# A change to a kernel

A Trainium2 kernel in Tile. Each change is traced through the code before it is run; then its result is given, and at the end why.

## The inputs

From the reference program:

~~~python
D_MODEL = 1024
BATCH = 1
SEQ = 256
DEPTH = 2
HEAD_DIM = 64
ROPE_THETA = 10000.0
GRID_W = 64
Q_BLOCK = 128
EPS = 1e-6
NEG_INF = -1e30
DA_HEADS = 4
GQ_HEADS = 8
GQ_KV = 2
DIL_GROUPS = ((128, 1), (512, 4), (2048, 16))
DIL_HEADS = 8
WIN_BLOCK = 64
NA_HEADS = 8
NA_ROWS = 8
NA_COLS = 16
NA_QC = 16
NA_KC_BLK = NA_QC + NA_COLS
N_BRANCH = 4
BRANCH_W = 512
D_FF = 2816
CONV_W = 3
A_QK = DA_HEADS * 2 * HEAD_DIM
A_V = DA_HEADS * 2 * HEAD_DIM
B_Q = GQ_HEADS * HEAD_DIM
B_KV = GQ_KV * HEAD_DIM
C_QKV = len(DIL_GROUPS) * DIL_HEADS * HEAD_DIM
D_QKV = NA_HEADS * HEAD_DIM
GATE_W = N_BRANCH * D_MODEL
PART_SIZES = (A_QK, A_QK, A_V, B_Q, B_KV, B_KV, C_QKV, C_QKV, C_QKV, D_QKV, D_QKV, D_QKV, GATE_W)
N_IN = sum(PART_SIZES)
kernel_name = 'hybrid_gated_mixer_encoder'
_drawn_inputs = setup_inputs
def setup_inputs(seed: int = 0) -> dict:
    key = jax.random.key(seed)
    ks = jax.random.split(key, 16)
    def nrm(k, shape, scale):
        return jax.random.normal(k, shape, jnp.float32) * scale
    return {
        'x': nrm(ks[0], (BATCH, SEQ, D_MODEL), 1.0),
        'norm1_g': 1.0 + nrm(ks[1], (DEPTH, D_MODEL), 0.02),
        'w_in': nrm(ks[2], (DEPTH, D_MODEL, N_IN), D_MODEL ** -0.5),
        'qk_g': 1.0 + nrm(ks[3], (DEPTH, N_BRANCH, 2, HEAD_DIM), 0.02),
        'lam': nrm(ks[4], (DEPTH, 4, HEAD_DIM), 0.1),
        'subln_g': 1.0 + nrm(ks[5], (DEPTH, 2 * HEAD_DIM), 0.02),
        'rpb': nrm(ks[6], (DEPTH, NA_HEADS, 2 * NA_ROWS - 1, 2 * NA_COLS - 1), 0.1),
        'w_branch': nrm(ks[7], (DEPTH, N_BRANCH, BRANCH_W, D_MODEL), BRANCH_W ** -0.5),
        'w_out': nrm(ks[8], (DEPTH, D_MODEL, D_MODEL), D_MODEL ** -0.5),
        'norm2_g': 1.0 + nrm(ks[9], (DEPTH, D_MODEL), 0.02),
        'w_up': nrm(ks[10], (DEPTH, D_MODEL, 2 * D_FF), D_MODEL ** -0.5),
        'conv_w': nrm(ks[11], (DEPTH, CONV_W, 2 * D_FF), CONV_W ** -0.5),
        'conv_b': nrm(ks[12], (DEPTH, 2 * D_FF), 0.02),
        'w_down': nrm(ks[13], (DEPTH, D_FF, D_MODEL), D_FF ** -0.5),
    }
def setup_inputs(seed=0):
    import zlib
    import numpy as np
    out = dict(_drawn_inputs(seed))
    spreads = {}
    factors = {'qk_g': 3.715, 'subln_g': 4.483, 'rpb': 4.034, 'norm2_g': 2.8, 'conv_b': 2.818}
    for name, (base, spread) in spreads.items():
        noise = np.random.default_rng([zlib.crc32(name.encode()), seed]).standard_normal(out[name].shape)
        drawn = base * np.exp(spread * noise) if base else spread * noise
        out[name] = jnp.asarray(drawn.astype(out[name].dtype))
    for name, factor in factors.items():
        out[name] = (out[name] * factor).astype(out[name].dtype)
    return out
~~~

## The kernel

This version passes the check below. Parts that the changes do not touch are left out, as marked.

~~~python
import math
from contextlib import ExitStack
import numpy as np
import concourse.bass as bass
import concourse.tile as tile
from concourse import mybir
from concourse.masks import make_identity
F32 = mybir.dt.float32
F32R = mybir.dt.float32r
AF = mybir.ActivationFunctionType
ALU = mybir.AluOpType
AX = mybir.AxisListType
DM = 1024
S = 256
DEPTH = 2
HD = 64
DFF = 2816
N_IN = 12544
EPS = 1e-6
BIG = 1e30
AQ, AK, AV, BQ, BKV, CQ, CK, CV, DQ, DK, DV, GATES = (
    0, 512, 1024, 1536, 2048, 2304, 3840, 5376, 6912, 7424, 7936, 8448)
MA, MB, MC, MD = range(4)
LOAD_AHEAD = 3
def constants():
# ... lines 26 to 28 left out
    def angles(pos, dim):
        inv = np.float32(10000.0) ** (-(np.arange(0, dim, 2, dtype=np.float32) / np.float32(dim)))
        return (pos.astype(np.float32)[..., None] * inv.astype(np.float32)).astype(np.float32)
    def half_split(a):
        c, s = np.cos(a), np.sin(a)
        return np.concatenate([c, c], -1), np.concatenate([-s, s], -1)
# ... lines 35 to 39 left out
    rope[:, 1, 1] = np.concatenate([sr, sc], -1)
    p = np.arange(128)
    cb = 2 * np.arange(2)[None] + p[:, None] // 64
    c = 16 * cb + p[:, None] // 4 % 4 * 4 + p[:, None] // 16 % 4
    kc = np.clip(16 * cb - 8, 0, 32)[..., None] + np.arange(32)
    start = np.clip(c - 8, 0, 48)[..., None]
    maskd = np.where((kc >= start) & (kc < start + 16), 0.0, BIG).astype(np.float32)
    maskc = np.zeros((128, 2, 384), np.float32)
    cls = p // 4 % 4
    same = np.where(cls[:, None] == cls[None, :64], 0.0, BIG)
    for a in range(2):
        maskc[:, a, :256] = np.where(np.abs(tile_tok[:, a][:, None] - tok[None]) <= 64, 0.0, BIG)
        maskc[:64, a, 320:] = same[:64]
        maskc[64:, a, 256:320] = same[64:]
    perm = np.zeros((128, 128), np.float32)
    perm[64 * (p // 64) + 16 * (3 - p % 4) + 15 - (4 * (p // 4 % 4) + p // 16 % 4), p] = 1.0
    return np.concatenate([rope.reshape(128, -1), maskd.reshape(128, -1), perm], 1), maskc
def half(a, t):
    return a[..., t * 128:(t + 1) * 128]
def four(p):
    return p.rearrange("p (k n) -> p k n", k=4)
ORDER = "qD kB kD qB kA vD qA vA gD0 kC1 kC0 qC1 bD0 gD1 vC0 qC0 qC2 bD1 kC2 vC1 vC2 gB0 bB0 gB1 bB1 gA0 bA0 gA1 bA1 gC0 bC0 gC1 bC1"
UNITS = {MD: (11, 0.85), MB: (9.75, 1.1), MA: (22.75, 1.1), MC: (37.5, 0.8)}
class Trunk:
    def __init__(self, tc, ctx, d):
        self.tc, self.nc, self.d = tc, tc.nc, d
        pool = lambda name, bufs, **kw: ctx.enter_context(tc.tile_pool(name=name, bufs=bufs, **kw))
        self.cp = pool("consts", 1)
        self.wp = pool("weights", 5)
        self.ap = pool("acts", 1)
        self.tp = pool("temps", 2)
        self.pp = pool("psum", 1, space=bass.MemoryType.PSUM)
        self.n = 0
        self.pairs = set()
        self.hold = {}
        self.late = set()
        self.jobs = []
        self.sched = {}
    def name(self, s):
        self.n += 1
        return f"{s}_{self.n}"
    def sb(self, pool, tag, shape, dt=F32, bufs=None):
        kw = {} if bufs is None else {"bufs": bufs}
        return pool.tile(shape, dt, tag=tag, name=self.name(tag), **kw)
    def t4(self, shape, dt=F32):
        return self.sb(self.ap, "t4", shape, dt, bufs=16)
    def ps(self, tag, shape=(128, 512)):
        bufs = {"mm": 4, "s": 1, "tp": 2, "o": 1}[tag]
        return self.pp.tile(list(shape), F32, tag=tag, name=self.name(tag), bufs=bufs)
    def small(self, tag, cols, bufs=4):
        return self.sb(self.tp, "sm_" + tag, [128, cols], F32, bufs=bufs)
    def setup(self):
        nc, d = self.nc, self.d
        self.x = self.cp.tile([128, 2, DM], F32, tag="x", name="x")
        self.ident = self.cp.tile([128, 128], F32, tag="ident", name="ident")
        make_identity(nc, self.ident)
        self.mhalf = self.cp.tile([128, 8], F32, tag="mhalf", name="mhalf")
        nc.gpsimd.memset(self.mhalf, -0.5)
        self.cst = self.cp.tile([128, 704], F32, tag="cst", name="cst")
        self.maskc = self.cp.tile([128, 2, 384], F32, tag="maskc", name="maskc")
        self.rope = self.cst[:, :512].rearrange("p (m c t d) -> p m c t d", m=2, c=2, t=2)
        self.maskd = self.cst[:, 512:576].rearrange("p (t k) -> p t k", t=2)
        self.perm = self.cst[:, 576:]
        self.hTh = self.cp.tile([128, 8, S], F32R, tag="hTh", name="hTh")
        self.hTl = self.cp.tile([128, 8, S], F32R, tag="hTl", name="hTl")
        self.tab = self.cp.tile([128, 3, 2, 2, 2, 64], F32, tag="tab", name="tab")
        self.dtab = self.cp.tile([128, 64], F32, tag="dtab", name="dtab")
        self.cwT = self.cp.tile([128, 4, 44], F32, tag="cwT", name="cwT")
    def late_setup(self):
        nc, d = self.nc, self.d
        nc.sync.dma_start(self.cst, d["cst"])
        nc.sync.dma_start(self.maskc, d["maskc"])
    def dram(self, name, offset, ap):
        t = self.d[name]
        return bass.AP(t.tensor, offset, ap)
    def rows(self, name, u, c0, n):
        return self.dram(name, u * DM + c0, [[4 * DM, 16], [64 * DM, 4], [1, n]])
    def load_g(self, l, which):
        g = self.t4([128, DM])
        self.nc.sync.dma_start(g, self.dram(which, l * DM, [[0, 128], [1, DM]]))
        return g
    def rsqrt_mean(self, dst, ss, n):
        nc = self.nc
        nc.gpsimd.tensor_scalar(dst, ss, EPS, None, op0=ALU.add)
        nc.gpsimd.tensor_tensor(dst, dst, self.mhalf[:, :n], ALU.pow)
    def prologue(self, l):
        nc = self.nc
        qkg = self.sb(self.tp, "qn", [128, 512], F32, bufs=3).rearrange("p (m k d) -> p m k d", m=4, k=2)
        nc.sync.dma_start(qkg, self.dram("qk_g", l * 512, [[0, 128], [1, 512]]))
        lam = self.sb(self.tp, "t2", [128, 512], F32, bufs=1)[:, :256].rearrange("p (a d) -> p a d", a=4)
        nc.sync.dma_start(lam, self.dram("lam", l * 256, [[0, 128], [1, 256]]))
        self.sg = self.sb(self.cp, "sg", [128, 1], F32, bufs=2)
        nc.sync.dma_start(self.sg, self.dram("subln_g", l * 128, [[1, 128], [1, 1]]))
        self.lambda_init = 0.8 - 0.6 * math.exp(-0.3 * l)
# ... lines 134 to 148 left out
        nc.vector.scalar_tensor_tensor(self.dtab, qkg[:, MD, 0, :], -0.125, qkg[:, MD, 1, :], op0=ALU.mult, op1=ALU.mult)
        pr = self.sb(self.tp, "lamp", [128, 2, 64], F32, bufs=1)
        lv = lam.rearrange("p (a b) d -> p a b d", b=2)
        nc.vector.tensor_tensor(pr, lv[:, :, 0, :], lv[:, :, 1, :], ALU.mult)
        s2 = self.small("lam", 2, 2)
        nc.vector.tensor_reduce(s2, pr, AX.X, ALU.add)
        nc.scalar.activation(s2, s2, AF.Exp)
        self.neglam = self.sb(self.cp, "neglam", [128, 1], F32, bufs=2)
        nc.vector.tensor_tensor(self.neglam, s2[:, 1:2], s2[:, 0:1], ALU.subtract)
        nc.vector.tensor_scalar(self.neglam, self.neglam, -self.lambda_init, None, op0=ALU.add)
        nc.vector.tensor_scalar(self.sg, self.sg, 1.0 - self.lambda_init, None, op0=ALU.mult)
    def bias_loads(self, l):
        self.braw = []
        for t in range(2):
            raw = self.t4([128, 8, 125])
            for s in range(2):
                cb = 2 * t + s
                off = l * 3720 + 124 + min(max(16 * cb - 8, 0), 32) - 16 * cb
                for r in range(4):
                    self.nc.sync.dma_start(raw[64 * s + 16 * r:64 * s + 16 * r + 16],
                                           self.dram("rpb", off + 31 * r, [[1, 16], [465, 8], [1, 125]]))
            self.braw.append(raw)
    def neigh_bias(self, slots=None):
        self.G = self.sb(self.ap, "G", [128, 2048], F32, bufs=1)
        self.dbias = self.G.rearrange("p (t h k) -> p t h k", t=2, h=8)
        for i in range(4):
            t, h = i // 2, 4 * (i % 2)
            p = self.ps(("s", "tp", "tp", "o")[i])
            self.nc.tensor.matmul(p[:, :500], self.perm, self.braw[t][:, h:h + 4, :], start=True, stop=True)
            if slots is None:
                self.bias_out(p, t, h)
            else:
                self.at(slots + i, 2, lambda p=p, t=t, h=h: self.bias_out(p, t, h, (self.last_split,)))
    def bias_out(self, p, t, h, after=None):
        base, mb = p[:], self.maskd[:, t, :]
        mk = bass.AP(mb.tensor, mb.offset, [mb.ap[0], (0, 4), (4, 8), (1, 4)])
        for j in range(4):
            rows = bass.AP(base.tensor, base.offset + 125 * j, [base.ap[0], (31, 4), (4, 8), (1, 4)])
            out = self.dbias[:, t, h + j, :].rearrange("p (u c r) -> p r c u", u=4, c=8)
            with self.behind(after):
                self.nc.vector.tensor_tensor(out, mk, rows, ALU.subtract)
    def conv_params(self, l):
        nc = self.nc
        raw = self.t4([44, 4, 128])
        nc.sync.dma_start(raw[:, 0:3, :], self.dram("conv_w", l * 3 * 2 * DFF, [[128, 44], [2 * DFF, 3], [1, 128]]))
        nc.sync.dma_start(raw[:, 3, :], self.dram("conv_b", l * 2 * DFF, [[128, 44], [1, 128]]))
        self.cwraw = raw
    def conv_transpose(self):
        p = self.ps("tp")
        for j in range(4):
            self.nc.tensor.transpose(p[:, j * 44:(j + 1) * 44], self.cwraw[:, j, :], self.ident[:44, :44])
        self.nc.vector.tensor_copy(self.cwT, p[:, :176].rearrange("p (j c) -> p j c", j=4))
    def add_jobs(self, *jobs):
        self.jobs.extend(jobs)
    def load(self, j):
        if j >= len(self.jobs):
            return
        job = self.jobs[j]
        job["w"] = self.sb(self.wp, "w", [128, 2048], F32, bufs=3)
        for dst, src in job["src"](job["w"][:]):
            self.nc.sync.dma_start(dst, src)
    def split(self, i):
        j, c = divmod(i, 2)
        if j >= len(self.jobs):
            return
        job = self.jobs[j]
        hi = self.sb(self.wp, "hi", [128, 1024], F32R, bufs=5)
        lo = self.sb(self.wp, "lo", [128, 1024], F32R, bufs=5)
        w = job["w"][:, c * 1024:(c + 1) * 1024]
        self.nc.scalar.copy(hi, w)
        self.last_split = self.nc.vector.tensor_tensor(lo, w, hi[:].bitcast(F32), ALU.subtract).ins
        job.setdefault("hl", []).append((hi, lo))
    def at(self, j, q, fn):
        self.sched.setdefault((j, q), []).append(fn)
    def fat(self, s, fn):
        j = math.floor(s)
        self.at(j, int((s - j) * 4), fn)
# ... lines 226 to 254 left out
    def behind(self, last):
        stack = ExitStack()
        for i in last or ():
            stack.enter_context(self.tc.issue_after(i))
        return stack
    def mm3(self, out, xh, xl, wh, wl, first, last, stationary_w=False):
        mm = self.nc.tensor.matmul
        if stationary_w:
            mm(out, wh, xh, start=first, stop=False)
            mm(out, wl, xh, start=False, stop=False)
            mm(out, wh, xl, start=False, stop=last)
        else:
            mm(out, xh, wh, start=first, stop=False)
            mm(out, xh, wl, start=False, stop=False)
            mm(out, xl, wh, start=False, stop=last)
    def tok_block(self, src, xs, kt0, nkt, tot, out, cols, tile_major=False, local=False):
        steps = [(k, t) for k in range(nkt) for t in range(2)]
        if tile_major:
            steps = [(k, t) for t in range(2) for k in range(nkt)]
        per = len(steps) // 4
        nh = nkt // 2
        def mm(hl, q):
            xh, xl = xs()
            o = out()
            hv, lv = ([hl[h][i].rearrange("p (k n) -> p k n", k=nh) for h in range(len(hl))] for i in range(2))
            todo = steps[q * per:(q + 1) * per]
            if tile_major and isinstance(o[1], tuple) and q >= 2:
                todo = [(k, 1) for k in range(nkt)]
            for k, t in todo:
                kt = kt0 + k
                kx = k if local else kt
                h, lo = hv[k // nh], lv[k // nh]
                parts = [(o[t], 0, cols)] if not isinstance(o[t], tuple) else [(o[t][i], i * cols // 2, cols // 2) for i in range(2)]
                if tile_major and len(parts) == 2:
                    parts = [parts[q - 2]]
                for p, c0, cn in parts:
                    self.mm3(p[:, :cn], half(xh[:, kx, :], t), half(xl[:, kx, :], t), h[:, k % nh, c0:c0 + cn], lo[:, k % nh, c0:c0 + cn], kt == 0, kt == tot - 1)
        return {"src": src, "mm": mm}
    def wsrc(self, name, base, ld, row0, nkt, col0, cols):
        def src(w):
            return [(w.rearrange("p (k n) -> p k n", k=nkt),
                     self.dram(name, base + row0 * ld + col0, [[ld, 128], [128 * ld, nkt], [1, cols]]))]
        return src
    def in_block(self, l, col0, tile_major=False):
        cell = {}
        def out():
            if "o" not in cell:
                cell["o"] = [self.ps("mm"), self.ps("mm")]
            return cell["o"]
        xs = lambda: (self.hTh, self.hTl)
        for h in range(2):
            self.add_jobs(self.tok_block(self.wsrc("w_in", l * DM * N_IN, N_IN, h * 512, 4, col0, 512),
                                         xs, h * 4, 4, 8, out, 512, tile_major=tile_major))
        return cell
    def norm_vec(self, t, g, ss, n):
        nc = self.nc
        rs = self.small("nr", 1)
        nc.vector.tensor_scalar(rs, ss[:, 0:1], ss[:, 1:2], EPS, op0=ALU.add, op1=ALU.add)
        if n == 3:
            nc.vector.tensor_tensor(rs, rs, ss[:, 2:3], ALU.add)
        nc.gpsimd.tensor_tensor(rs, rs, self.mhalf[:, :1], ALU.pow)
        xn = self.t4([128, DM])
        for i in range(2):
            s = slice(i * 512, (i + 1) * 512)
            nc.vector.scalar_tensor_tensor(xn[:, s], self.x[:, t, s], rs[:, 0:1], g[i] if isinstance(g, list) else g[:, s], op0=ALU.mult, op1=ALU.mult)
        return xn
    def norm_tr(self, t, xn, by_token=False):
        for i in range(2):
            p = self.ps("mm")
            for k in range(4):
                self.last_tr = self.nc.tensor.transpose(p[:, k * 128:(k + 1) * 128], xn[:, i * 512 + k * 128:i * 512 + (k + 1) * 128], self.ident).ins
            hl = [a[:, i * 4:i * 4 + 4, :] for a in (self.hTh, self.hTl)]
            if not by_token:
                last = self.evac_split([(four(p), *(half(a, t) for a in hl))])
                continue
            pv = p.rearrange("p (k u c r) -> p u k c r", k=4, u=2, c=16)
# ... lines 331 to 333 left out
    def evac_split(self, parts, scale=None):
        nc = self.nc
        for p, h, lo in parts:
            i0 = nc.scalar.copy(h, p) if scale is None else nc.scalar.activation(h, p, AF.Copy, scale=scale)
        for p, h, lo in parts:
            if scale is None:
                i1 = nc.vector.tensor_tensor(lo, p, h.bitcast(F32), ALU.subtract)
            else:
                i1 = nc.vector.scalar_tensor_tensor(lo, p, scale, h.bitcast(F32), op0=ALU.mult, op1=ALU.subtract)
        return i0.ins, i1.ins
    def sumsq(self, t, cols, ss, i, vector=False):
        junk = self.sb(self.tp, "sq", [128, 512], F32, bufs=1)
        if vector:
            xs = self.x[:, t, cols]
            self.nc.vector.tensor_tensor_reduce(junk[:, :cols.stop - cols.start], xs, xs, 1.0 / DM, 0.0, ALU.mult, ALU.add, ss[:, i:i + 1])
            return
        self.nc.scalar.activation(junk[:, :cols.stop - cols.start], self.x[:, t, cols], AF.Square, scale=1.0 / 32.0,
                                  accum_out=ss[:, i:i + 1])
    def qk_vec(self, p, t, m, k, nh, res):
        nc = self.nc
        w = nh * 64
        sq = self.sb(self.tp, "sq", [128, 512], F32, bufs=1)
        nc.scalar.activation(sq[:, :w], p[:, :w], AF.Square, scale=0.125)
        rs = self.small("qr", 8)
        hv = lambda a: a.rearrange("p (h d) -> p h d", d=64)
        nc.vector.tensor_reduce(rs[:, :nh], hv(sq[:, :w]), AX.X, ALU.add)
        self.rsqrt_mean(rs[:, :nh], rs[:, :nh], nh)
        qn = self.sb(self.tp, "qn", [128, 512], F32, bufs=3)
        nc.vector.tensor_tensor(hv(qn[:, :w]), hv(p[:, :w]), rs[:, :nh].unsqueeze(2).to_broadcast([128, nh, 64]), ALU.mult)
        if m == MD:
# ... lines 364 to 366 left out
        else:
            t2 = self.sb(self.tp, "t2", [128, 512], F32, bufs=1)
            hw = 16 if m == MB else 32
            rv = lambda a: a.rearrange("p (h b w) -> p h b w", b=2, w=hw)
            tv = lambda a: a.rearrange("p (a b w) -> p a b w", b=2, w=hw)
            na = 64 // (2 * hw)
            for a in range(na):
                for b in range(2):
                    o = t2[:, :w].rearrange("p (h a b w) -> p h a b w", a=na, b=2, w=hw)[:, :, a, b, :]
                    i = qn[:, :w].rearrange("p (h a b w) -> p h a b w", a=na, b=2, w=hw)[:, :, a, 1 - b, :]
                    sv = tv(self.tab[:, m, k, 1, t, :])[:, a, b, :]
                    nc.vector.tensor_tensor(o, i, sv.unsqueeze(1).to_broadcast([128, nh, hw]), ALU.mult)
            nc.vector.tensor_tensor(hv(qn[:, :w]), hv(qn[:, :w]),
                                    self.tab[:, m, k, 0, t, :].unsqueeze(1).to_broadcast([128, nh, 64]), ALU.mult)
            nc.vector.tensor_tensor(qn[:, :w], qn[:, :w], t2[:, :w], ALU.add)
        res[t] = qn
    def head_transpose(self, qn):
        p = self.ps("tp")
        for i in range(4):
            self.nc.tensor.transpose(p[:, i * 128:(i + 1) * 128], qn[:, i * 128:(i + 1) * 128], self.ident)
        return p
    def qk_transpose(self, res, t, dst, m, k):
        nc = self.nc
        qn = res[t]
        if m == MB and k == 1:
            p = self.ps("tp")
            dup = self.sb(self.tp, "t2", [128, 512], F32, bufs=1)
            src = qn[:, :128].rearrange("p (g d) -> p g d", g=2).unsqueeze(2).to_broadcast([128, 2, 2, 64])
            nc.vector.tensor_copy(dup[:, :256].rearrange("p (g r d) -> p g r d", g=2, r=2), src)
            for i in range(2):
                nc.tensor.transpose(p[:, i * 128:(i + 1) * 128], dup[:, i * 128:(i + 1) * 128], self.ident)
            self.evac_split([(p[:, :256].rearrange("p (k n) -> p k n", k=2), half(dst[:, 0], t), half(dst[:, 1], t))])
            return
        p = self.head_transpose(qn)
        if m == MD and k == 0:
            src = p.rearrange("p (k u c j) -> p u k c j", k=4, u=2, c=4)
            out = dst.rearrange("p k (c u j) -> p u k c j", c=4, u=4)
            for u in range(2):
                nc.scalar.copy(out[:, 2 * t + u], src[:, u])
            return
        nc.scalar.copy(dst[:, :, t * 128:(t + 1) * 128], p.rearrange("p (k n) -> p k n", k=4))
    def unit(self, u):
        return {"S": lambda: self.score(u), "T": lambda: self.transp(u), "V": lambda: self.pv(u)}
    def dense_score(self, out, st, h, t):
        mm = self.nc.tensor.matmul
        q = half(st["qs"][h % 2][:, h // 2], t)
        if "ks" not in st:
            for i in range(2):
                mm(out, q, st["kT"][0][:, i, h // 4, :], start=i == 0, stop=i == 1)
            return
        r = slice(64 * (h % 2), 64 * (h % 2) + 64)
        mm(out, q, st["ks"][h % 2][:, h // 2, :], start=True, stop=False)
        mm(out, q[r], st["ks"][2][r, h // 2, :], start=False, stop=True)
    def score(self, u):
        nc = self.nc
        m, t = u["m"], u["t"]
        st = u["st"]
        p = self.ps("s")
        e = self.sb(self.tp, "e", [128, 512], F32, bufs=3)
        u["e"] = e
        if "sums" not in st:
            st["sums"] = {}
        if t not in st["sums"]:
            st["sums"][t] = self.small("sums", 8)
        sums = st["sums"][t]
        if m == MC:
            h = u["h"]
            pr, r = h // 2, slice(64 * (h % 2), 64 * (h % 2) + 64)
            self.dense_score(p[:, :256], st, h, t)
            for b in range(2):
                bs = slice(t * 128 + 64 * b, t * 128 + 64 * b + 64)
                for g in (1, 2):
                    c0 = 256 + 64 * ((g - 1) if b == 0 else (2 - g))
                    nc.tensor.matmul(p[64 * b:64 * b + 64, c0:c0 + 64], st["qT"][g][r, pr, bs], st["kT"][g][r, pr, bs], start=True, stop=True)
            mn = self.small("mn", 4)
            nc.vector.tensor_tensor_reduce(e[:, :384], p[:, :384], self.maskc[:, t, :], 1.0, 3e38, ALU.add, ALU.min, mn[:, 0:1])
            nc.scalar.activation(e[:, :384], e[:, :384], AF.Exp, scale=-1.0, bias=mn[:, 0:1], accum_out=sums[:, h:h + 1])
            return
        if m == MD:
            mn = self.small("mn", 4)
            heads = [2 * i + u["k"] for i in range(4)]
            r = slice(64 * u["k"], 64 * u["k"] + 64)
            for i, h in enumerate(heads):
                kv = st["kT"][0][r, h // 2, :].rearrange("p (u x) -> p u x", u=4)
                for s in range(2):
                    cb = 2 * t + s
                    c0 = min(max(16 * cb - 8, 0), 32)
                    nc.tensor.matmul(p[64 * s:64 * s + 64, i * 128:(i + 1) * 128], st["qT"][0][r, h // 2, 64 * cb:64 * cb + 64],
                                     kv[:, :, c0:c0 + 32], start=True, stop=True)
            for i, h in enumerate(heads):
                s = slice(i * 128, (i + 1) * 128)
                nc.vector.tensor_tensor_reduce(e[:, s], p[:, s], self.dbias[:, t, h, :], 1.0, 3e38, ALU.add, ALU.min, mn[:, i:i + 1])
                nc.scalar.activation(e[:, s], e[:, s], AF.Exp, scale=-1.0, bias=mn[:, i:i + 1], accum_out=sums[:, h:h + 1])
            return
        k = u["k"]
        h0 = 4 * (k // 2) + k % 2
        heads = (h0, h0 + 2)
        for i, h in enumerate(heads):
            self.dense_score(p[:, i * 256:(i + 1) * 256], st, h, t)
        mn = self.small("mn", 4)
        nc.vector.tensor_reduce(mn[:, :2], p.rearrange("p (c k) -> p c k", c=2), AX.X, ALU.max, negate=True)
        for i, h in enumerate(heads):
            s = slice(i * 256, (i + 1) * 256)
            c = 2 * k + i if m == MB else h
            nc.scalar.activation(e[:, s], p[:, s], AF.Exp, bias=mn[:, i:i + 1], accum_out=sums[:, c:c + 1])
        if m == MA and k % 2 == 1:
# ... lines 473 to 477 left out
            for i in range(2):
                s = slice(i * 256, (i + 1) * 256)
                nc.vector.scalar_tensor_tensor(e[:, s], e[:, s], cf[:, 2 + i:3 + i], e0[:, s], op0=ALU.mult, op1=ALU.add)
        if m == MB:
            r = self.small("cf", 4)
            nc.vector.reciprocal(r[:, :2], sums[:, 2 * k:2 * k + 2])
            for i in range(2):
                s = slice(i * 256, (i + 1) * 256)
                nc.scalar.activation(e[:, s], e[:, s], AF.Copy, scale=r[:, i:i + 1])
        st["prev"] = e
    def transp(self, u):
# ... lines 489 to 492 left out
        p = self.ps("tp")
# ... lines 494 to 496 left out
        if u["m"] == MB:
            u["pt"] = [self.sb(self.tp, "pt", [128, 512], F32R, bufs=4) for i in range(2)]
            self.evac_split([(p, *u["pt"])])
            return
        pt = self.sb(self.tp, "pt", [128, 512], F32, bufs=4)
        nc.vector.tensor_copy(pt[:, :n * 128], p[:, :n * 128])
        u["pt"] = pt
    def pv(self, u):
# ... lines 505 to 507 left out
        m, t, st, pt = u["m"], u["t"], u["st"], u["pt"]
# ... lines 509 to 514 left out
        if m == MC:
            h = u["h"]
            s = slice(h * 64, (h + 1) * 64)
            for i in range(2):
                nc.tensor.matmul(o[:, s], blk(i), v[0][:, i, s], start=i == 0, stop=False)
            for b in range(2):
                nc.tensor.matmul(o[64 * b:64 * b + 64, s], blk(2)[:, 64 * b:64 * b + 64], v[1 + b][:, t, s], start=False, stop=True)
        elif m == MD:
            for i in range(4):
                h = 2 * i + u["k"]
                hs = slice(h * 64, (h + 1) * 64)
                for s in range(2):
                    nc.tensor.matmul(o[64 * s:64 * s + 64, hs], blk(i)[:, 64 * s:64 * s + 64], v[1 + t][:, s, hs], start=True, stop=True)
        elif m == MA:
            for c in range(2):
                h = u["k"] - 1 + c
                s = slice(h * 128, (h + 1) * 128)
                for i in range(2):
                    nc.tensor.matmul(o[:, s], blk(2 * c + i), v[0][:, i, s], start=i == 0, stop=i == 1)
        else:
            g, par = u["k"] // 2, u["k"] % 2
            ph, pl = (a.rearrange("p (i k q) -> p k i q", i=2, k=2) for a in pt)
            for i in range(2):
                vh, vl = (v[:, j, i, g * 64:g * 64 + 64] for j in range(2))
                self.mm3(o[:64, par * 256:(par + 1) * 256], ph[:, i], pl[:, i], vh, vl, i == 0, i == 1, stationary_w=True)
            if par:
                self.o_over_q(st, o, slice(2 * g, 2 * g + 2), t * 128, 128)
                del st["o"][t]
            return
        if u["last"]:
            self.finish(u, o)
    def finish(self, u, o):
        nc = self.nc
        m, t, st = u["m"], u["t"], u["st"]
# ... lines 549 to 552 left out
        if "osb" not in st:
            st["osb"] = self.t4([128, 2, 512])
        osb = st["osb"]
        r = self.small("rcp", 8)
        if m == MA:
            nc.vector.reciprocal(r[:, :4], sums.rearrange("p (h c) -> p h c", c=2)[:, :, 0])
            sq = self.sb(self.tp, "sq", [128, 512], F32, bufs=1)
            nc.vector.tensor_tensor(hv(osb[:, t, :]), hv(o[:]), r[:, :4].unsqueeze(2).to_broadcast([128, 4, 128]), ALU.mult)
            nc.scalar.activation(sq, osb[:, t, :], AF.Square, scale=1.0 / math.sqrt(128.0))
# ... lines 562 to 568 left out
    def o_tiles(self, st):
        if "oT" not in st:
            st["oT"] = [self.t4([128, 4, S], F32R) for i in range(2)]
        return st["oT"]
    def o_over_q(self, st, o, pairs, t0, n):
        st["oT"] = st["qs"]
        oh, ol = (a[:, pairs, t0:t0 + n] for a in st["oT"])
        ov = o.rearrange("p (a i q) -> p a i q", a=2, q=n)
        self.evac_split([(ov[:64, a], oh[64 * a:64 * a + 64], ol[64 * a:64 * a + 64]) for a in range(2)])
    def o_transpose(self, st, m, t):
# ... lines 579 to 581 left out
        p = self.ps("tp")
        for i in range(4):
            nc.tensor.transpose(p[:, i * 128:(i + 1) * 128], st["osb"][:, t, i * 128:(i + 1) * 128], self.ident)
        oh, ol = self.o_tiles(st)
        if m == MD:
            pv = p.rearrange("p (k s u j) -> p s k u j", k=4, s=2, u=4)
            v = lambda a: a.rearrange("p k (u t s j) -> p t s k u j", u=4, t=2, s=2)[:, t]
            self.evac_split([(pv[:, s], v(oh)[:, s], v(ol)[:, s]) for s in range(2)])
        else:
            self.evac_split([(four(p), half(oh, t), half(ol, t))], scale=st["scale"][:, 0:1] if m == MA else None)
    def layer(self, l):
        nc = self.nc
        base = len(self.jobs)
        J = lambda s: base + s
        if not hasattr(self, "neglam_l"):
            self.neglam_l, self.sg_l = {}, {}
        def start():
            if l == 0:
                self.late_setup()
                self.bias_loads(0)
            self.prologue(l)
            if l == 0:
                self.neigh_bias()
            self.neglam_l[l] = self.neglam
            self.sg_l[l] = self.sg
        stt = [{"qT": {}, "kT": {}, "v": []} for _ in range(4)]
        slot = [0]
        def qk(m, k, c, col0, tile_major=False):
            cell = self.in_block(l, col0, tile_major)
            slot[0] += 2
            e = slot[0] - 1
            res = {}
            def vec(t):
                self.qk_vec(cell["o"][t], t, m, k, 8, res)
            def tr(t):
                T = stt[m]["kT" if k else "qT"]
                if t == 0:
                    T[c] = self.t4([128, 4, S])
                self.qk_transpose(res, t, T[c], m, k)
            def tr_q(t):
                if t == 0:
                    stt[m]["qs"] = [self.t4([128, 4, S], F32R) for i in range(2)]
                p = self.head_transpose(res[t])
                self.evac_split([(four(p[64 * i:64 * i + 64]), half(a[64 * i:64 * i + 64], t), half(a[64 - 64 * i:128 - 64 * i], t))
                                 for i, a in enumerate(stt[m]["qs"])])
            def tr_k(t):
                if t == 0:
                    stt[m]["ks"] = [self.t4([128, 4, S], F32R) for i in range(3)]
                p = self.head_transpose(res[t])
                lo = stt[m]["ks"][2]
                for i in range(2):
                    r = slice(64 * i, 64 * i + 64)
                    hi = stt[m]["ks"][i]
                    for j in range(2):
                        nc.scalar.copy(half(hi[64 * j:64 * j + 64], t), four(p[r]))
                    nc.vector.tensor_tensor(half(lo[r], t), four(p[r]), half(hi[r], t).bitcast(F32), ALU.subtract)
            f = tr if m == MD or c else (tr_k if k else tr_q)
            self.at(J(e), 3, lambda: vec(0))
            self.at(J(e), 3, lambda: vec(1))
            self.at(J(e + 2), 0, lambda: f(0))
            self.at(J(e + 2), 2, lambda: f(1))
        def vblock(m, col0, g=0):
            cell = self.in_block(l, col0)
            slot[0] += 2
            e = slot[0] - 1
            def ev():
                v = stt[m]["v"]
                if g == 0:
                    v.append(self.t4([128, 2, 512]))
                elif g == 1:
                    v.extend([self.t4([128, 2, 512]), self.t4([128, 2, 512])])
                for t in range(2):
                    o = cell["o"][t]
                    if g == 0:
                        nc.scalar.copy(v[0][:, t, :], o)
                        continue
                    for b in range(2):
                        r = slice(64 * b, 64 * b + 64)
                        w = r if g == 1 else slice(64 - 64 * b, 128 - 64 * b)
                        nc.scalar.copy(v[1 + b][w, t, :], o[r])
            def windows():
                v = stt[MD]["v"]
                for i in range(2):
                    v.append(self.t4([128, 2, 512]))
                for cb in range(4):
                    c0 = min(max(16 * cb - 8, 0), 32)
                    for u in range(4):
                        nc.sync.dma_start(v[1 + cb // 2][32 * u:32 * u + 32, cb % 2, :],
                                          v[0][64 * (u % 2) + c0:64 * (u % 2) + c0 + 32, u // 2, :])
            self.at(J(e), 3, ev)
            if m == MD:
                self.at(J(e + 1), 1, windows)
        def bkv():
            cell = {}
            def out():
                if "o" not in cell:
                    cell["o"] = [self.ps("mm"), self.ps("mm")]
                return cell["o"]
            self.add_jobs(self.tok_block(self.wsrc("w_in", l * DM * N_IN, N_IN, 0, 8, BKV, 256),
                                         lambda: (self.hTh, self.hTl), 0, 8, 8, out, 256))
            slot[0] += 1
            e = slot[0] - 1
            res = {}
            def vec():
                v = stt[MB]["v"] = self.t4([128, 2, 2, 128], F32R)
                for t in range(2):
                    self.qk_vec(cell["o"][t], t, MB, 1, 2, res)
                    self.evac_split([(cell["o"][t][:, 128:256], v[:, 0, t], v[:, 1, t])])
            def tr(t):
                T = stt[MB]["kT"]
                if t == 0:
                    T[0] = self.t4([128, 2, 2, S], F32R)
                self.qk_transpose(res, t, T[0], MB, 1)
            self.at(J(e), 3, vec)
            self.at(J(e + 2), 0, lambda: tr(0))
            self.at(J(e + 2), 2, lambda: tr(1))
        def gate(i, c):
            cell = self.in_block(l, GATES + i * DM + c * 512)
            slot[0] += 2
            e = slot[0] - 1
            def ev():
                self.gates = self.sb(self.ap, "gates", [128, 2, 512], F32, bufs=1)
                for t in range(2):
                    nc.scalar.activation(self.gates[:, t], cell["o"][t], AF.Tanh, scale=0.5)
            self.at(J(e), 3, ev)
        def branch(i, c, first):
            cell = {}
            def out():
                if "o" not in cell:
                    cell["o"] = [self.ps("mm"), self.ps("mm")]
                return cell["o"]
            xs = lambda: stt[i]["oT"]
            self.add_jobs(self.tok_block(self.wsrc("w_branch", (l * 4 + i) * 512 * DM, DM, 0, 4, c * 512, 512),
                                         xs, 0, 4, 4, out, 512))
            slot[0] += 1
            e = slot[0] - 1
            def ev():
                if first and c == 0:
                    self.G = self.sb(self.ap, "G", [128, 2048], F32, bufs=1)
                for t in range(2):
                    g, mg = self.gates[:, t], self.mslice(c, t)
                    if first:
                        nc.vector.scalar_tensor_tensor(mg, g, 1.0, cell["o"][t], op0=ALU.add, op1=ALU.mult)
                    else:
                        nc.vector.scalar_tensor_tensor(g, g, 1.0, cell["o"][t], op0=ALU.add, op1=ALU.mult)
                        nc.vector.tensor_tensor(mg, mg, g, ALU.add)
            self.at(J(e), 3, ev)
        def units(m, s0, step=1):
            n = {MA: 4, MB: 4, MC: 8, MD: 2}[m]
            i = 0
            for t in range(2):
                for k in range(n):
                    u = {"m": m, "t": t, "st": stt[m], "l": l, "last": k == n - 1, ("h" if m == MC else "k"): k}
                    s = s0 + i * step
                    self.fat(J(s), lambda u=u: self.score(u))
                    self.fat(J(s + 1.25), lambda u=u: self.transp(u))
                    self.fat(J(s + 2), lambda u=u: self.pv(u))
                    i += 1
        def scale_a():
            stt[MA]["scale"] = self.sg_l[l]
        seen = set()
        for what in ORDER.split():
# ... lines 744 to 754 left out
            elif kind == "g":
                gate(i, c)
                if i not in seen:
                    for t in range(2):
                        self.at(J(slot[0] - 1), t, lambda i=i, t=t: self.o_transpose(stt[i], i, t))
            else:
                branch(i, c, seen <= {i})
# ... lines 762 to 771 left out
        def merged_t(i, t):
            if i not in mt:
                mt[i] = (self.t4([128, 4, S], F32R), self.t4([128, 4, S], F32R))
            p = self.ps("tp")
            for k in range(4):
                nc.tensor.transpose(p[:, k * 128:(k + 1) * 128], self.mslice(i, t)[:, k * 128:(k + 1) * 128], self.ident)
            self.evac_split([(four(p), half(mt[i][0][:], t), half(mt[i][1][:], t))], scale=0.5)
        for t in range(2):
            self.at(J(ns - 3), 1 + t, lambda t=t: merged_t(0, t))
            self.at(J(ns), t, lambda t=t: merged_t(1, t))
        acc = {}
        def wout_out(c):
            def out():
                if c not in acc:
                    acc[c] = [self.ps("mm"), self.ps("mm")]
                    if c == 1:
                        acc[c][1] = (acc[c][1], self.ps("o"))
                return acc[c]
            return out
# ... lines 791 to 796 left out
        def resid(t, cols, src, i):
            if t not in sst:
                sst[t] = self.small("ss", 4)
            xs = self.x[:, t, cols]
            nc.vector.tensor_tensor(xs, xs, src, ALU.add)
            self.sumsq(t, cols, sst[t], i, vector=(t, i) == (1, 2))
        def out_c0(t):
            resid(t, slice(0, 512), acc[0][t], 0)
        def pre_norm2():
            self.g2 = self.load_g(l, "norm2_g")
            self.conv_params(l)
# ... lines 808 to 835 left out
        def up(p, z, cells):
            def mm(hl, q):
                for c in range(2):
                    if "o" not in cells[c]:
                        cells[c]["o"] = self.ps("mm")
                hv, lv = (a.rearrange("p (k n) -> p k n", k=4) for a in hl[q // 2])
                for k in (2 * q, 2 * q + 1):
                    for c in range(2):
                        cs = slice(c * 128, (c + 1) * 128)
                        self.mm3(cells[c]["o"][:, z * 256:(z + 1) * 256], self.hTh[:, k, :], self.hTl[:, k, :], hv[:, k % 4, cs], lv[:, k % 4, cs],
                                 k == 0, k == 7, stationary_w=True)
            self.add_jobs({"src": self.wsrc("w_up", l * DM * 2 * DFF, 2 * DFF, 0, 8, z * DFF + p * 256, 256), "mm": mm})
            slot[0] += 1
        def post(c, cell):
            o = cell["o"]
            y = self.sb(self.tp, "e", [128, 512], F32, bufs=3)
            cw = lambda j, z: self.cwT[:, j, z * 22 + c:z * 22 + c + 1]
            for z in range(2):
# ... lines 854 to 857 left out
                nc.vector.scalar_tensor_tensor(y[:, b:b + 255], o[:, b + 1:b + 256], cw(2, z), y[:, b:b + 255],
                                               op0=ALU.mult, op1=ALU.add)
            s = self.sb(self.tp, "pt", [128, 512], F32, bufs=4)
            nc.scalar.activation(s[:, :256], y[:, :256], AF.Silu)
            nc.vector.tensor_tensor(s[:, 256:], s[:, :256], y[:, 256:], ALU.mult)
            if c % 4 == 0:
                gh[c // 4] = (self.t4([128, 4, S], F32R), self.t4([128, 4, S], F32R))
            h, lo = (a[:, c % 4, :].rearrange("p (u c r) -> p r c u", u=4, c=16) for a in gh[c // 4])
            g = s[:, 256:].rearrange("p (r c u) -> p r c u", r=4, c=16)
            nc.scalar.copy(h, g)
            nc.vector.tensor_tensor(lo, g, h.bitcast(F32), ALU.subtract)
        for p in range(11):
            cells = [{}, {}]
# ... lines 871 to 875 left out
        def down(i):
            def mm(hl, q):
                if not dacc:
                    dacc.extend([self.ps("s"), self.ps("tp"), self.ps("tp"), self.ps("o")])
                steps = [(k, t) for k in range(2) for t in range(2)]
                pairs = [(steps[q][0], steps[q][1], c) for c in range(2)]
                if i == 9:
                    pairs = [(q % 2, q // 2, c) for c in range(2)]
                if i == 10:
                    pairs = [(k, q // 2, q % 2) for k in range(2)]
                for k, t, c in pairs:
                    kt = 2 * i + k
                    g, gl = gh[kt // 4]
                    sl = slice(t * 128, (t + 1) * 128)
                    cs = slice(c * 512, (c + 1) * 512)
                    self.mm3(dacc[2 * t + c][:, :], g[:, kt % 4, sl], gl[:, kt % 4, sl], hl[k][0][:, cs], hl[k][1][:, cs], kt == 0, kt == 21)
            self.add_jobs({"src": self.wsrc("w_down", l * DFF * DM, DM, i * 256, 2, 0, 1024), "mm": mm})
            slot[0] += 1
        for i in range(11):
# ... lines 895 to 897 left out
        def fin(t, c):
            cs = slice(c * 512, (c + 1) * 512)
            xs = self.x[:, t, cs]
            nc.vector.tensor_tensor(xs, xs, dacc[2 * t + c], ALU.add)
# ... lines 902 to 915 left out
            def lg():
                self.g1 = self.load_g(l + 1, "norm1_g")
# ... lines 918 to 922 left out
    def mslice(self, c, t):
        o = c * 1024 + t * 512
        return self.G[:, o:o + 512]
    def keep_warm(self, n, w):
        p = self.ps("s")
        for i in range(n):
            last = self.nc.tensor.matmul(p[:, :w], self.ident, self.cst[:, :w], start=True, stop=True).ins
        return (last,)
    def first_norm(self):
        nc, d = self.nc, self.d
        warm = self.small("warm", 1, 1)
        nc.scalar.activation(warm, self.mhalf[:, :1], AF.Exp)
        job = self.jobs[0]
        job["w"] = self.sb(self.wp, "w", [128, 2048], F32, bufs=3)
        (dst, src), = job["src"](job["w"][:])
        for t in range(2):
            for u in (2 * t, 2 * t + 1):
                nc.sync.dma_start(self.x[64 * (u % 2):64 * (u % 2) + 64, t, :], self.rows("x", u, 0, DM))
            nc.sync.dma_start(dst[:, 2 * t:2 * t + 2], bass.AP(src.tensor, src.offset + t * 256 * N_IN, [src.ap[0], (src.ap[1][0], 2), src.ap[2]]))
            if t == 0:
                row = self.t4([1, DM])
                nc.scalar.dma_start(row, self.dram("norm1_g", 0, [[DM, 1], [1, DM]]))
        ones = self.small("ones", 128, 1)[:1]
        nc.gpsimd.memset(ones, 1.0)
        g = [self.ps("mm") for i in range(2)]
        for i in range(2):
            nc.tensor.matmul(g[i], ones, row[:, i * 512:(i + 1) * 512], start=True, stop=True)
        for t in range(2):
            ss = self.small("ss", 4)
            for i in range(2):
                self.sumsq(t, slice(i * 512, (i + 1) * 512), ss, i)
            xn = self.norm_vec(t, g, ss, 2)
            if t == 0:
                self.norm_tr(0, xn)
            else:
                self.at(0, 0, lambda: self.norm_tr(1, xn))
def trunk_kernel(tc, d):
    with ExitStack() as ctx:
        k = Trunk(tc, ctx, d)
        for l in range(DEPTH):
            k.layer(l)
        k.setup()
        k.first_norm()
        k.run()
_INS = ["x", "norm1_g", "w_in", "qk_g", "lam", "subln_g", "rpb", "w_branch", "w_out", "norm2_g", "w_up", "conv_w", "conv_b", "w_down"]
def build(shapes):
    import concourse.bacc as _bacc
    nc = _bacc.Bacc("TRN2", target_bir_lowering=False, num_devices=1)
    d = {n: nc.dram_tensor(f"in_{n}_dram", s, mybir.dt.float32, kind="ExternalInput").ap() for n, s in shapes.items()}
    d["out"] = nc.dram_tensor("out_0_dram", (1, S, DM), mybir.dt.float32, kind="ExternalOutput").ap()
    with tile.TileContext(nc, schedule_with_timeline_sim=True) as tc:
        trunk_kernel(tc, d)
    return nc
def kernel(**inputs):
    from concourse.bass_utils import run_bass_kernel_spmd as _run
    arrays = {n: np.ascontiguousarray(inputs[n]) for n in _INS}
    arrays["cst"], arrays["maskc"] = constants()
    nc = build({n: a.shape for n, a in arrays.items()})
    r = _run(nc, [{f"in_{n}_dram": a for n, a in arrays.items()}], core_ids=[0])
    return r.results[0]["out_0_dram"]
~~~

## The check

Each version is built for the chip and then run in the instruction-level simulator with its race detector on. The run must end, and the outputs must be finite and agree with the reference within bounds. A version can fail by a data race, a semaphore race, a deadlock, NaN or inf, wrong values, a read of memory that it has not written, or a refusal by the build. The simulator fills memory that was never written with NaN and refuses most reads of bytes that still belong to an earlier tile. Tile gives a tile its slot at its first write; tiles of one tag take their slots in the order in which the code first writes them, while other ready work may be reordered; a deadlock over slots is found when the kernel is built.

## Change 1, to the kernel above

~~~diff
--- before.py
+++ after.py
@@ -414,9 +414,8 @@
             for i in range(2):
                 mm(out, q, st["kT"][0][:, i, h // 4, :], start=i == 0, stop=i == 1)
             return
-        r = slice(64 * (h % 2), 64 * (h % 2) + 64)
-        mm(out, q, st["ks"][h % 2][:, h // 2, :], start=True, stop=False)
-        mm(out, q[r], st["ks"][2][r, h // 2, :], start=False, stop=True)
+        for i in range(2):
+            mm(out, q, st["ks"][2 * i + h % 2][:, h // 2, :], start=i == 0, stop=i == 1)
     def score(self, u):
         nc = self.nc
         m, t = u["m"], u["t"]
@@ -626,15 +625,15 @@
                                  for i, a in enumerate(stt[m]["qs"])])
             def tr_k(t):
                 if t == 0:
-                    stt[m]["ks"] = [self.t4([128, 4, S], F32R) for i in range(3)]
+                    stt[m]["ks"] = [self.t4([128, 4, S], F32R) for i in range(4)]
                 p = self.head_transpose(res[t])
-                lo = stt[m]["ks"][2]
                 for i in range(2):
                     r = slice(64 * i, 64 * i + 64)
-                    hi = stt[m]["ks"][i]
+                    hi, lo = stt[m]["ks"][i], stt[m]["ks"][2 + i]
                     for j in range(2):
                         nc.scalar.copy(half(hi[64 * j:64 * j + 64], t), four(p[r]))
-                    nc.vector.tensor_tensor(half(lo[r], t), four(p[r]), half(hi[r], t).bitcast(F32), ALU.subtract)
+                    for j in range(2):
+                        nc.vector.tensor_tensor(half(lo[64 * j:64 * j + 64], t), four(p[r]), half(hi[r], t).bitcast(F32), ALU.subtract)
             f = tr if m == MD or c else (tr_k if k else tr_q)
             self.at(J(e), 3, lambda: vec(0))
             self.at(J(e), 3, lambda: vec(1))
~~~

### Trace

1. The diff, hunk by hunk.
- `dense_score`: the second matmul goes from 64 contraction rows, `q[r]` against `ks[2][r]`, to all 128 rows of `ks[2 + h % 2]`. The PSUM output is the same, still two matmuls per head.
- `tr_k`: `ks` grows from 3 to 4 tiles of tag `t4`. Each low part is written to both partition halves, so there are four VectorE subtracts per token tile instead of two. No explicit semaphore is touched.

2. Does the new sum have the right value? `tr_q` writes even heads' high part to rows 0-63 of `qs[0]` and low part to rows 64-127. `qs[1]` has high at 64-127 and low at 0-63. With h=0, `ks[0]` holds kh twice and `ks[2]` holds kl twice. The result is qh·kh + ql·kh + qh·kl + ql·kl. With h=1 it uses `ks[1]` and `ks[3]`, again the same head twice. The only addition is ql·kl, a tiny correction. Values are sound. Start flags: i=0 starts, i=1 accumulates on the same columns and the same 128 output partitions, so the written bits behave as before.

3. Are all rows of `ks[2]` and `ks[3]` written before a read? For i=0 and i=1, j=0 writes rows 0-63 and j=1 writes rows 64-127; t=0 and t=1 cover columns 0-127 and 128-255. Yes, under those names.

4. Is each subtract legal? For i=0, j=1 the output starts at partition 64 while `p[r]` and `hi[r]` start at 0. The inputs are one PSUM and one SBUF operand, within the Trainium skill's limit of one PSUM tensor input on VectorE, and it is not the case of two SBUF inputs in different quadrants. The output is in SBUF. `hi[r]` is written by the preceding copies with j=i, and Tile orders that read after write. Closed.

5. Does `t4` with `bufs=16` have a slot for the extra tiles? Bytes do not grow, since the tag keeps 16 slots of 4096 bytes; live tiles are the question. `tr_k` serves kA and kC0. Job numbers from `ORDER`: qD 0-1, kB 2, kD 3-4, qB 5-6, kA 7-8, vD 9-10, qA 11-12, vA 13-14, gD0 15-16, kC1 17-18, kC0 19-20, qC1 21-22, bD0 23, gD1 24-25, vC0 26-27, qC0 28-29, qC2 30-31, bD1 32. Lines 744-754 and 762-771, which dispatch `ORDER` and `UNITS`, are left out; the printed starts are taken as offsets from the layer's first job.

6. Early trip, slot 10: D qT and kT 2, B kT and v 2, B qs 2, A ks now 4, total 10. vD and its windows bring 13. At 16: B 4, A ks 4 + qs 2 + v 1, `osb` of D 1, oT of D 2, total 14. This fits.

7. Middle trip, slot 22. B scores end at 9.75+7.7=17.45 and its pv at 19.45, so B kT and v are gone, but B qs serves as oT until bB1 at 44. Live: B 2, A 7, D oT 2 (read again by bD1 at 32), kC1 1, and kC0's ks 4. That is 16 exactly. Before the change it was 14. At slot 24 `T[c]` of qC1 is the 17th.

8. Is a 17th tile itself fatal? The old code reaches 17 too: 15 after qC1, 16 with vC0 at 27.75, and A's `osb` at 28.05. There the missing slot comes from A's scores: t=1 scores and their transposes need no `t4`, the last score is at 30.45, and the next head transposes of C come at 31. Scores complete, A ks and qs go free, and `osb` gets its slot. So the count alone does not decide; the release path must be followed.

9. New code, release through A's scores. qC1's `head_transpose` for t=0 and t=1 (24.0, 24.5) each fill a `tp` tile; the scalar copy into `T[1]` has no slot, so both `tp` buffers stay held. A's `transp` for k=1 is at 23.85+1.25=25.1, later in `tp` order, and cannot start. Tag `e` has 3 buffers: the k=1 tile waits for its transpose, k=3 (k=2 having been combined into it) is held, t=1 k=0 takes the third. The next score has no `e`. A's scores for t=1 never finish, so A's ks and qs stay live. A's v needs pv, which needs that transpose.

10. Release through D's oT: it needs all of bD1, both token tiles of `mm`, which has 4 buffers. vC0's `ev` writes `v[0]`, a later `t4` tile, so its two `mm` tiles stay held. qC0's vectors fill two of the three `qn` buffers, and its transposes wait for `tp`. qC2's vec(0) takes the third `qn`; vec(1) finds none, so one `mm` tile of qC2 stays. That leaves one `mm` buffer, and bD1 asks for two. bD1 cannot finish and oT of D is not freed.

11. Other holders: B oT ends at 44, kC1 and C's ks are read from 37.5 on, all behind the same tags. Can reordering help? It may move ready work, but first writes within `t4`, `tp`, `mm`, `e` and `qn` keep code order, which is what closes the cycle. Left-out lines of `transp` and `run` could shift a quarter, yet A's second-tile scores lie well past 24 either way.

12. Weighing: arithmetic, operands and coverage hold. The extra low tiles in A and in C together raise the live count by two, filling all 16 slots before qC1's transpose is evacuated, and each release sits behind that evacuation through `tp`, `e`, `qn` or `mm`. The forecast is a slot deadlock, met when the build schedules the first layer. The residual doubt is the omitted dispatch of `ORDER` and `UNITS`.

Verdict before the run: it deadlocks (chance of passing: 10 in 100).

### Result

The version deadlocked.

~~~text
DeadlockException: Deadlock detected!
Tile t4_403_2007 (needed by I-2013, InstTensorCopy from kernel.py::407) is waiting for a slot of tag 't4' of pool 'acts' (bufs=16); all of that tag's slots are held by t4_135_725, t4_136_726, t4_164_856, t4_165_857, t4_166_858, t4_167_859, t4_251_1286, t4_252_1287, t4_266_1361, t4_288_1468, t4_289_1469, t4_343_1741, t4_366_1850, t4_367_1851, t4_368_1852, t4_369_1853.
Tile tp_414_2064 (needed by I-2065, InstMatmult from kernel.py::495) is waiting for a slot of tag 'tp' of pool 'psum' (bufs=2); all of that tag's slots are held by tp_404_2008, tp_407_2030.
Tile e_455_2247 (needed by I-2254, InstActivation from kernel.py::470) is waiting for a slot of tag 'e' of pool 'temps' (bufs=3); all of that tag's slots are held by e_395_1979, e_426_2116, e_435_2165.
Tile s_463_2295 (needed by I-2297, InstMatmult from kernel.py::418) is waiting for a slot of tag 's' of pool 'psum' (bufs=1); all of that tag's slots are held by s_454_2246.
Tile mm_479_2356 (needed by I-2358, InstMatmult from kernel.py::267) is waiting for a slot of tag 'mm' of pool 'psum' (bufs=4); all of that tag's slots are held by mm_423_2107, mm_424_2108, mm_446_2213, mm_447_2214.
Tile w_507_2493 (needed by I-2494, InstDMACopy from kernel.py::209) is waiting for a slot of tag 'w' of pool 'weights' (bufs=3); all of that tag's slots are held by w_458_2273, w_476_2350, w_488_2406.
Tile hi_489_2408 (needed by I-2410, InstTensorCopy from kernel.py::218) is waiting for a slot of tag 'hi' of pool 'weights' (bufs=5); all of that tag's slots are held by hi_452_2242, hi_459_2275, hi_461_2291, hi_477_2352, hi_481_2370.
If the tiles on a line above must be live at the same time, raise bufs= for their tag or give some of them another tag.
  line 979, in kernel: nc = build({n: a.shape for n, a in arrays.items()})
  line 972, in build: with tile.TileContext(nc, schedule_with_timeline_sim=True) as tc:
~~~

## Trying a fix

Steps 7 and 9 found it: t4_403, the first tile of qC1 that I-2013 writes, is the 17th while 16 hold `bufs=16`, and tp_404 and tp_407 stay filled. One repair is to supply one slot more; raising `t4` itself serves both users of `tr_k`.

~~~diff
--- before.py
+++ after.py
@@ -83,5 +83,5 @@
         return pool.tile(shape, dt, tag=tag, name=self.name(tag), **kw)
     def t4(self, shape, dt=F32):
-        return self.sb(self.ap, "t4", shape, dt, bufs=16)
+        return self.sb(self.ap, "t4", shape, dt, bufs=17)
     def ps(self, tag, shape=(128, 512)):
         bufs = {"mm": 4, "s": 1, "tp": 2, "o": 1}[tag]
~~~

With 17 slots qC1's tile is placed and both `tp` tiles drain. vC0's `v[0]` then waits, but A's remaining scores need no `t4` and release six tiles. Near slot 46 the C tiles, two `osb` tiles and A's `oT` count 17 exactly. The new risk is space: printed tiles come to about 208,200 bytes a partition, so 4,096 more leave roughly 500 of about 212,800, and left-out tiles could exceed that. Chance of passing: 72 in 100.

The patched version passed the check.

The run confirms that one more `t4` slot lets the build finish and the tiles fit; it does not test the counts near slot 46, nor was the patched version run on a chip. It cures the fault, keeps the whole change and gives up 4096 bytes per partition.

## Why change 1 failed

The rule, from the check's text and the message: a tile waits at its first write for a slot of its tag, and one tag's tiles take slots in code order. Before the change, `qC1`'s tile still had a slot, so its copies freed the `tp` buffers. The later wait for a slot fell on A's `osb`, which A's scores do not need, so those scores could finish and free A's `ks` and `qs`.

On a chip. The build stops while the instructions are being ordered, so no program exists and nothing reaches a chip.

The trace in hindsight. Steps 7 and 9 decided it, and their counts and chain hold.

Step 10 is false: "qC2's vec(0) takes the third `qn`" and "That leaves one `mm` buffer, and bD1 asks for two". All four `mm` buffers are held, mm_423 and mm_424 by `vC0` and mm_446 and mm_447 by `qC0`. With both of `qC0`'s accumulators still held, its vectors have not finished reading them, so "qC0's vectors fill two of the three `qn` buffers" is false as well. The first waiter, mm_479, is `qC2`'s first accumulator, so `qC2` never reaches its vectors. The message lists no `qn` wait, so naming `qn` in steps 11 and 12 is unsupported.

Job numbers in step 5 rest on the left-out dispatch; the message fits them. The patched version passed with 17 slots, which fits step 8: a count one above the slots is not fatal while the release path stays open.

To carry over. When a change adds a long-lived tile to a helper called for several branches, count the tag's live tiles at each later first write, and follow whether any release waits behind that write through the other tags. A count one above `bufs` does not decide alone, since the old kernel by its printed schedule also asked for a seventeenth.
